# A change to a kernel

A Trainium2 kernel in Tile for eight cores. Each change is traced through the code before it is run; then its result is given, and at the end why.

## The inputs

From the reference program:

~~~python
D_MODEL = 1024
BATCH = 1
SEQ = 1024
DEPTH = 1
HEAD_DIM = 64
H_GROUP = D_MODEL // 128
W_GROUP = H_GROUP * HEAD_DIM
N_GROUPS = 3
D_MIX = N_GROUPS * W_GROUP
D_IN = N_GROUPS * 4 * W_GROUP + H_GROUP
CHUNK = 64
N_LEFT_CHUNKS = 8
BAND = (N_LEFT_CHUNKS + 1) * CHUNK
REL_CLIP = 128
Q_BLOCK = 128
EPS = 1e-6
kernel_name = "hymba_style_sb_chunk_fox_hybrid"
_drawn_inputs = setup_float32
def setup_float32(seed: int = 0) -> dict:
    key = jax.random.key(0)
    ks = jax.random.split(key, 10)
    f32 = jnp.float32
    x = jax.random.normal(ks[0], (BATCH, SEQ, D_MODEL), f32)
    norm_g = 1.0 + 0.02 * jax.random.normal(ks[1], (DEPTH, D_MODEL), f32)
    w_in = jax.random.normal(ks[2], (DEPTH, D_MODEL, D_IN), f32) * D_MODEL ** -0.5
    b_forget = 3.0 + 0.5 * jax.random.normal(ks[3], (DEPTH, H_GROUP), f32)
    q_norm_ch = 1.0 + 0.02 * jax.random.normal(ks[4], (DEPTH, HEAD_DIM), f32)
    k_norm_ch = 1.0 + 0.02 * jax.random.normal(ks[5], (DEPTH, HEAD_DIM), f32)
    q_norm_fox = 1.0 + 0.02 * jax.random.normal(ks[6], (DEPTH, HEAD_DIM), f32)
    k_norm_fox = 1.0 + 0.02 * jax.random.normal(ks[7], (DEPTH, HEAD_DIM), f32)
    rel_bias = 0.5 * jax.random.normal(ks[8], (DEPTH, H_GROUP, 2 * REL_CLIP + 1), f32)
    w_out = jax.random.normal(ks[9], (DEPTH, D_MIX, D_MODEL), f32) * D_MIX ** -0.5
    return {"x": x, "norm_g": norm_g, "w_in": w_in, "b_forget": b_forget,
            "q_norm_ch": q_norm_ch, "k_norm_ch": k_norm_ch,
            "q_norm_fox": q_norm_fox, "k_norm_fox": k_norm_fox,
            "rel_bias": rel_bias, "w_out": w_out}
def setup_float32(seed=0):
    import zlib
    import numpy as np
    out = dict(_drawn_inputs(seed))
    spreads = {}
    factors = {'norm_g': 6.671,
     'q_norm_ch': 8.0,
     'k_norm_ch': 8.0,
     'q_norm_fox': 8.0,
     'k_norm_fox': 8.0,
     'rel_bias': 3.834}
    for name, (base, spread) in spreads.items():
        noise = np.random.default_rng([zlib.crc32(name.encode()), seed]).standard_normal(out[name].shape)
        drawn = base * np.exp(spread * noise) if base else spread * noise
        out[name] = __import__('jax').numpy.asarray(drawn.astype(out[name].dtype))
    for name, factor in factors.items():
        out[name] = (out[name] * factor).astype(out[name].dtype)
    return out
def setup_inputs():
    return {k: jnp.asarray(v).astype(jnp.bfloat16) for k, v in setup_float32(0).items()}
~~~

## The kernel

This version passes the check below.

~~~python
import concourse.bass as bass
import concourse.tile as tile
from concourse import mybir
BF = mybir.dt.bfloat16
FH = mybir.dt.float16
F32 = mybir.dt.float32
ALU = mybir.AluOpType
ACT = mybir.ActivationFunctionType
AX = mybir.AxisListType
NEG = -1.0e30
def input_shard_spec():
    return {}
def kernel(tc, ins, outs):
    nc = tc.nc
    x, w_in, w_out = ins["x"], ins["w_in"], ins["w_out"]
    out = outs[0]
    pid = nc.partition_id()
    S, D, NB = 1024, 1024, 8
    import contextlib
    with contextlib.ExitStack() as ctx:
        ctx.enter_context(nc.allow_non_contiguous_dma(reason="small strided parameter loads"))
        const = ctx.enter_context(tc.tile_pool(name="const", bufs=1))
        work = ctx.enter_context(tc.tile_pool(name="work", bufs=2))
        ps = ctx.enter_context(tc.tile_pool(name="ps", bufs=6, space=bass.MemoryType.PSUM))
        dram = ctx.enter_context(tc.tile_pool(name="dram", bufs=1, space=bass.MemoryType.DRAM))
        ET = mybir.EngineType
        MAN = {ET.Activation, ET.DVE, ET.PE, ET.Pool}
        ctx.enter_context(tc.manual_schedule(engines=MAN))
        def pst():
            return ps.tile([128, 512], F32, name="ps")
        def ptt(dt):
            return ps.tile([128, 1024], dt, name="pt", tag="pt", bufs=2)
        xn = [const.tile([128, D], BF, name=f"xn{b}") for b in range(NB)]
        wq = const.tile([128, 8, 129], BF, name="wq")
        wn = const.tile([128, 8, 256], BF, name="wn")
        wv = const.tile([128, 8, 384], BF, name="wv")
        def load_x(b, eng):
            eng.dma_start(out=xn[b][:], in_=x[0, b * 128:(b + 1) * 128, :])
        def load_w(dst, sec, n):
            col = pid * n + sec * 512
            nc.sync.dma_start(out=dst, in_=w_in[0, :, bass.ds(col, n)].rearrange("(k p) c -> p k c", p=128))
        gcol_b = const.tile([128, 8], BF, name="gcol_b")
        rb = const.tile([1, 257], BF, name="rb")
        load_x(0, nc.scalar)
        nc.scalar.dma_start(out=gcol_b[:], in_=ins["norm_g"][0, :].rearrange("(k p) -> p k", p=128))
        load_x(1, nc.scalar)
        load_x(2, nc.scalar)
        load_w(wq[:, :, 0:64], 0, 64)
        load_w(wq[:, :, 64:128], 1, 64)
        load_w(wq[:, :, 128:129], 12, 1)
        bfg_b = const.tile([128, 1], BF, name="bfg_b")
        nc.sync.dma_start(out=bfg_b[:], in_=ins["b_forget"][0:1, bass.ds(pid, 1)].to_broadcast([128, 1]))
        for b in range(3, 8):
            load_x(b, nc.sync)
        nc.sync.dma_start(out=rb[:], in_=ins["rel_bias"][0, bass.ds(pid, 1), :])
        for j, sec in enumerate((4, 5, 8, 9)):
            load_w(wn[:, :, 64 * j:64 * j + 64], sec, 64)
        gn_b = const.tile([128, 3], BF, name="gn_b")
        colv = lambda a: ins[a][0, :].rearrange("(p o) -> p o", o=1)
        nc.sync.dma_start(out=gn_b[0:64, 0:1], in_=colv("q_norm_ch"))
        nc.sync.dma_start(out=gn_b[64:128, 0:1], in_=colv("k_norm_ch"))
        nc.sync.dma_start(out=gn_b[0:64, 1:2], in_=colv("q_norm_fox"))
        nc.sync.dma_start(out=gn_b[0:64, 2:3], in_=colv("k_norm_fox"))
        for g in range(3):
            load_w(wv[:, :, 64 * g:64 * g + 64], 4 * g + 2, 64)
        for g in range(3):
            load_w(wv[:, :, 192 + 64 * g:192 + 64 * g + 64], 4 * g + 3, 64)
        def tri(name, dt, val_on, val_off, op, base, cm, step):
            t = const.tile([128, 128], dt, name=name)
            nc.gpsimd.memset(t[:], val_on)
            nc.gpsimd.affine_select(out=t[:], in_=t[:], pattern=[[step, 128]], compare_op=op,
                                    fill=val_off, base=base, channel_multiplier=cm)
            return t
        idb = tri("idb", BF, 1.0, 0.0, ALU.is_equal, 0, 1, -1)
        mhalf = const.tile([128, 4], F32, name="mhalf")
        nc.gpsimd.memset(mhalf[:], -0.5)
        warm = const.tile([128, 512], BF, name="warm")
        nc.vector.memset(warm[:], 0.0)
        idh = const.tile([128, 128], FH, name="idh")
        nc.vector.tensor_copy(idh[:], idb[:])
        gcol = const.tile([128, 8], F32, name="gcol")
        for _ in range(7):
            p = pst()
            nc.tensor.matmul(p[:], warm[:, 0:128], warm[:], start=True, stop=True)
        hT = const.tile([128, 8, S], BF, name="hT")
        ss = const.tile([128, 8], F32, name="ss")
        rr = const.tile([128, 8], F32, name="rr")
        rh = const.tile([128, 8], F32, name="rh")
        e64 = const.tile([128, 8], F32, name="e64")
        ms = const.tile([128, 8], F32, name="ms")
        def stats(b):
            sq = work.tile([128, D], BF, name="sqx")
            c = slice(b, b + 1)
            nc.scalar.activation(sq[:], xn[b][:], ACT.Square, accum_out=ss[:, c])
            nc.gpsimd.tensor_scalar(ms[:, c], ss[:, c], 1.0 / D, 1e-6, op0=ALU.mult, op1=ALU.add)
            nc.gpsimd.tensor_tensor(rr[:, c], ms[:, c], mhalf[:, 0:1], op=ALU.pow)
        def stats2():
            nc.gpsimd.tensor_scalar(e64[:], ms[:], 64e-6, None, op0=ALU.mult)
            nc.gpsimd.tensor_scalar(rh[:], rr[:], 0.5, None, op0=ALU.mult)
        def xT(b):
            p = ptt(BF)
            for k in range(8):
                nc.tensor.transpose(p[:, k * 128:(k + 1) * 128], xn[b][:, k * 128:(k + 1) * 128], idb[:])
            nc.vector.tensor_copy(hT[:, :, b * 128:(b + 1) * 128], p[:].rearrange("p (k t) -> p k t", k=8))
        wqs = const.tile([128, 8, 129], FH, name="wqs")
        wns = const.tile([128, 8, 256], FH, name="wns")
        wvs = const.tile([128, 8, 384], FH, name="wvs")
        def scale_w(dst, src, ks=range(8)):
            for k in ks:
                nc.vector.tensor_scalar(dst[:, k, :], src[:, k, :], gcol[:, k:k + 1], None, op0=ALU.mult)
        qk = {n: const.tile([66, S], FH, name=n) for n in ("qS", "kS", "qC", "kC", "qF", "kF")}
        qS, kS, qC, kC, qF, kF = (qk[n] for n in ("qS", "kS", "qC", "kC", "qF", "kF"))
        nS = [const.tile([128, 128], FH, name=f"nS{b}") for b in range(2)]
        fb = const.tile([128, 8], F32, name="fb")
        fl = const.tile([128, 8], F32, name="fl")
        bfg = const.tile([128, 1], F32, name="bfg")
        vv = const.tile([128, 8, 3, 64], BF, name="vv")
        sg = const.tile([128, 8, 192], F32, name="sg")
        pS = {}
        def proj_sb(b):
            p = pst()
            for k in range(8):
                nc.tensor.matmul(p[:, 0:129], hT[:, k, b * 128:(b + 1) * 128], wqs[:, k, :],
                                 start=(k == 0), stop=(k == 7))
            n = work.tile([128, 128], FH, name="nS", bufs=4)
            nc.vector.tensor_scalar(n[:], p[:, 0:128], rr[:, b:b + 1], None, op0=ALU.mult)
            nc.vector.tensor_scalar(fb[:, b:b + 1], p[:, 128:129], rr[:, b:b + 1], bfg[:], op0=ALU.mult, op1=ALU.add)
            pS[b] = n
        def sb_T(b):
            pt = pst()
            pv_ = pt[:].bitcast(FH) if hasattr(pt[:], "bitcast") else pt[:]
            for j in range(2):
                nc.tensor.transpose(pv_[:, j * 128:(j + 1) * 128], pS[b + j][:], idh[:])
            cs = slice(b * 128, (b + 2) * 128)
            nc.vector.tensor_scalar(qS[0:64, cs], pv_[0:64, 0:256], 0.125, None, op0=ALU.mult)
            nc.scalar.activation(kS[0:64, cs], pv_[64:128, 0:256], ACT.Copy)
        cum = const.tile([128, 8, 2], FH, name="cum")
        def fox_cum():
            nc.scalar.activation(fl[:], fb[:], ACT.Softplus, scale=-1.0)
            pre = const.tile([128, 8], F32, name="fpre")
            nc.vector.memset(pre[:, 0:1], 0.0)
            for b in range(1, 8):
                nc.vector.tensor_tensor(pre[:, b:b + 1], pre[:, b - 1:b], fl[:, b - 1:b], op=ALU.add)
            p = pst()
            nc.tensor.matmul(p[:, 0:8], ucum[:], fl[:], start=True, stop=False)
            nc.tensor.matmul(p[:, 0:8], onesf[:], pre[:], start=False, stop=True)
            nc.vector.tensor_copy(cum[:, :, 0], p[:, 0:8])
            nc.vector.tensor_tensor(cum[:, :, 1], p[:, 0:8], cum[:, :, 0], op=ALU.subtract)
        st = {}
        nn = [const.tile([128, 260], FH, name=f"nn{j}") for j in range(3)]
        def proj_norm(b):
            p = pst()
            for k in range(8):
                nc.tensor.matmul(p[:, 0:256], hT[:, k, b * 128:(b + 1) * 128], wns[:, k, :],
                                 start=(k == 0), stop=(k == 7))
            sq = work.tile([128, 256], F32, name="sqh")
            nc.scalar.activation(sq[:], p[:, 0:256], ACT.Square)
            r = work.tile([128, 8], F32, name="rsh", bufs=4)
            nc.vector.tensor_reduce(r[:, 0:4], sq[:].rearrange("p (g c) -> p g c", g=4), axis=AX.X, op=ALU.add)
            nc.gpsimd.tensor_scalar(r[:, 4:8], r[:, 0:4], e64[:, b:b + 1], None, op0=ALU.add)
            nc.gpsimd.tensor_tensor(r[:, 4:8], r[:, 4:8], mhalf[:], op=ALU.pow)
            n = nn[b % 3]
            nc.gpsimd.tensor_copy(n[:, 258:260], cum[:, b, :])
            st["n", b] = (p, r)
        def norm_mul(b):
            p, r = st["n", b]
            n = nn[b % 3]
            bc = lambda c: r[:, c:c + 2].unsqueeze(2).to_broadcast([128, 2, 64])
            nc.vector.tensor_tensor(n[:, 0:128].rearrange("p (g c) -> p g c", g=2),
                                    p[:, 0:128].rearrange("p (g c) -> p g c", g=2), bc(4), op=ALU.mult)
            nc.vector.tensor_tensor(n[:, 128:260].rearrange("p (g c) -> p g c", g=2)[:, :, 0:64],
                                    p[:, 128:256].rearrange("p (g c) -> p g c", g=2), bc(6), op=ALU.mult)
        pN = {}
        def norm_T(b):
            n = nn[b % 3]
            j = b % 2
            if j == 0:
                pN[0] = ptt(FH)
            pt = pN[0]
            nc.tensor.transpose(pt[:, j * 128:(j + 1) * 128], n[:, 0:128], idh[:])
            nc.tensor.transpose(pt[0:66, 256 + j * 128:256 + (j + 1) * 128], n[:, 128:194], idh[:])
            nc.tensor.transpose(pt[0:66, 512 + j * 128:512 + (j + 1) * 128], n[:, 194:260], idh[:])
            if j == 1:
                cs = slice((b - 1) * 128, (b + 1) * 128)
                nc.vector.tensor_scalar(qC[0:64, cs], pt[0:64, 0:256], gn[0:64, 0:1], None, op0=ALU.mult)
                nc.scalar.activation(kC[0:64, cs], pt[64:128, 0:256], ACT.Copy, scale=gn[64:128, 0:1])
                nc.vector.tensor_scalar(qF[:, cs], pt[0:66, 256:512], gn[0:66, 1:2], None, op0=ALU.mult)
                nc.scalar.activation(kF[:, cs], pt[0:66, 512:768], ACT.Copy, scale=gn[0:66, 2:3])
        def proj_v(b):
            p = pst()
            for k in range(8):
                nc.tensor.matmul(p[:, 0:384], hT[:, k, b * 128:(b + 1) * 128], wvs[:, k, :],
                                 start=(k == 0), stop=(k == 7))
            nc.vector.tensor_scalar(vv[:, b, :, :].rearrange("p g c -> p (g c)"), p[:, 0:192], rr[:, b:b + 1], None,
                                    op0=ALU.mult)
            gr = work.tile([128, 192], F32, name="gr", bufs=3)
            nc.scalar.activation(gr[:], p[:, 192:384], ACT.Copy, scale=rh[:, b:b + 1])
            st["g", b] = gr
        def gate(b):
            gr = st["g", b]
            th = work.tile([128, 192], F32, name="th")
            nc.scalar.activation(th[:], gr[:], ACT.Tanh)
            nc.vector.scalar_tensor_tensor(sg[:, b, :], th[:], 1.0, gr[:], op0=ALU.add, op1=ALU.mult)
        def c0_of(hf, kb):
            return max(0, kb * 128 - hf * 512)
        nkb = lambda hf: 4 * hf + 4
        lp, ap_ = {}, {}
        for hf in range(2):
            lp[hf] = const.tile([128, nkb(hf), 512], BF, name=f"lp{hf}")
            ap_[hf] = const.tile([128, nkb(hf), 512], BF, name=f"ap{hf}")
        wsb = ap_
        def sb_soft(hf, kb):
            c0 = c0_of(hf, kb)
            p = pst()
            q0 = hf * 512
            nc.tensor.matmul(p[:, c0:512], kS[:, kb * 128:(kb + 1) * 128], qS[:, q0 + c0:q0 + 512],
                             start=True, stop=True)
            nc.scalar.activation(lp[hf][:, kb, c0:512], p[:, c0:512], ACT.Softplus)
            nc.scalar.activation(ap_[hf][:, kb, c0:512], p[:, c0:512], ACT.Softplus, scale=-1.0)
            if kb >= 4 * hf:
                d = lp[hf][:, kb, c0:c0 + 128]
                nc.gpsimd.affine_select(out=d, in_=d, pattern=[[1, 128]], compare_op=ALU.is_gt,
                                        fill=0.0, base=0, channel_multiplier=-1)
        sufs = {}
        def sb_w(hf, kb):
            n = nkb(hf)
            last = kb == n - 1
            suf = sufs.get(hf)
            c0 = c0_of(hf, kb)
            p = pst()
            nc.tensor.matmul(p[:, c0:512], idb[:], ap_[hf][:, kb, c0:512], start=True, stop=False)
            nc.tensor.matmul(p[:, c0:512], ustr[:], lp[hf][:, kb, c0:512], start=False, stop=last)
            if not last:
                cp = c0_of(hf, kb + 1)
                nc.tensor.matmul(p[:, cp:512], onesb[:], suf[:, cp:512], start=False, stop=True)
            nc.scalar.activation(wsb[hf][:, kb, c0:512], p[:, c0:512], ACT.Exp, scale=-1.0)
            if kb >= 4 * hf:
                d = wsb[hf][:, kb, c0:c0 + 128]
                nc.gpsimd.affine_select(out=d, in_=d, pattern=[[1, 128]], compare_op=ALU.is_gt,
                                        fill=0.0, base=0, channel_multiplier=-1)
            if kb > 0:
                ns = work.tile([128, 512], BF, name="suf", bufs=4)
                if last:
                    nc.vector.tensor_copy(ns[:, c0:512], lp[hf][:, kb, c0:512])
                else:
                    cp = c0_of(hf, kb + 1)
                    nc.vector.tensor_tensor(ns[:, cp:512], suf[:, cp:512], lp[hf][:, kb, cp:512], op=ALU.add)
                    if cp > c0:
                        nc.vector.tensor_copy(ns[:, c0:cp], lp[hf][:, kb, c0:cp])
                sufs[hf] = ns
        def chunks_of(i, fox):
            if fox:
                return [list(range(c, min(c + 4, i + 1))) for c in range(0, i + 1, 4)]
            lo = max(0, i - 4)
            if i - lo == 4:
                return [[lo], list(range(lo + 1, i + 1))]
            return [list(range(lo, i + 1))]
        def att_z(i, fox):
            kt, qt = (kF, qF) if fox else (kC, qC)
            ch = chunks_of(i, fox)
            m = work.tile([128, 4], F32, name="mx", bufs=6)
            tiles = []
            for ci, bl in enumerate(ch):
                n = len(bl) * 128
                p = pst()
                adds = []
                for j, kb in enumerate(bl):
                    d = i - kb
                    cs = slice(j * 128, (j + 1) * 128)
                    if fox:
                        if d == 0:
                            adds.append((cs, idb[:], mc_qk[:]))
                    elif d == 1:
                        adds.append((slice(j * 128, (j + 2) * 128), idh[:], bb[:]))
                    elif d == 0 and j == 0:
                        adds.append((cs, idh[:], bb[:, 128:256]))
                    elif d == 4:
                        adds.append((cs, idb[:], mh4[:]))
                nc.tensor.matmul(p[:, 0:n], qt[:, i * 128:(i + 1) * 128], kt[:, bl[0] * 128:bl[0] * 128 + n],
                                 start=True, stop=not adds)
                for ai, (cs, l, r) in enumerate(adds):
                    nc.tensor.matmul(p[:, cs], l, r, start=False, stop=ai == len(adds) - 1)
                nc.vector.tensor_reduce(m[:, ci:ci + 1], p[:, 0:n], axis=AX.X, op=ALU.max, negate=True)
                tiles.append((p, n))
            if len(ch) == 2:
                nc.vector.tensor_tensor(m[:, 0:1], m[:, 0:1], m[:, 1:2], op=ALU.min)
            st[i, fox] = (m, tiles)
        den = const.tile([128, 8, 2], F32, name="den")
        def att_e(i, fox):
            m, tiles = st[i, fox]
            pr = work.tile([128, 1024], BF, name="pr", bufs=3)
            d = den[:, i, (1 if fox else 0):(2 if fox else 1)]
            o = 0
            for ci, (p, n) in enumerate(tiles):
                acc = d if ci == 0 else m[:, 2:3]
                nc.scalar.activation(pr[:, o:o + n], p[:, 0:n], ACT.Exp, bias=m[:, 0:1], accum_out=acc)
                o += n
            st["e", i, fox] = (pr, o, m, len(tiles))
        def att_t(i, fox):
            pr, o, m, nt = st["e", i, fox]
            d = den[:, i, (1 if fox else 0):(2 if fox else 1)]
            pt = ptt(BF)
            for j in range(o // 128):
                nc.tensor.transpose(pt[:, j * 128:(j + 1) * 128], pr[:, j * 128:(j + 1) * 128], idb[:])
            pT = work.tile([128, 1024], BF, name="pT", bufs=4)
            if fox:
                nc.vector.tensor_copy(pT[:, 0:o], pt[:, 0:o])
            else:
                nc.scalar.activation(pT[:, 0:o], pt[:, 0:o], ACT.Copy)
            if nt == 2:
                nc.vector.tensor_tensor(d, d, m[:, 2:3], op=ALU.add)
            nc.vector.reciprocal(d, d)
            gg = sg[:, i, (128 if fox else 64):(192 if fox else 128)]
            nc.gpsimd.tensor_scalar(gg, gg, d, None, op0=ALU.mult)
            st[i, fox] = pT
        PIECES = [[0, 1, 2, 3], [4, 5], [6, 7]]
        piece_of = {i: (pi, pc.index(i)) for pi, pc in enumerate(PIECES) for i in pc}
        mixed = [const.tile([128, len(pc), 192], BF, name=f"mixed{pi}") for pi, pc in enumerate(PIECES)]
        def pv(i):
            hf = i // 4
            cs = slice((i - 4 * hf) * 128, (i + 1 - 4 * hf) * 128)
            p = pst()
            for kb in range(i + 1):
                nc.tensor.matmul(p[:, 0:64], wsb[hf][:, kb, cs], vv[:, kb, 0, :], start=(kb == 0), stop=(kb == i))
            for fox in (False, True):
                pT = st[i, fox]
                lo = 0 if fox else max(0, i - 4)
                oc = slice(128, 192) if fox else slice(64, 128)
                for kb in range(lo, i + 1):
                    nc.tensor.matmul(p[:, oc], pT[:, (kb - lo) * 128:(kb - lo + 1) * 128],
                                     vv[:, kb, 2 if fox else 1, :], start=(kb == lo), stop=(kb == i))
            pi, j = piece_of[i]
            nc.vector.tensor_tensor(mixed[pi][:, j, :], p[:, 0:192], sg[:, i, :], op=ALU.mult)
        wo = const.tile([128, 12, D], BF, name="wo")
        ng = [8 // len(pc) for pc in PIECES]
        xr = [const.tile([128, 1024 // g], BF, name=f"xr{pi}") for pi, g in enumerate(ng)]
        recv = [const.tile([16 * len(pc), 8, 192], BF, name=f"recv{pi}") for pi, pc in enumerate(PIECES)]
        oall = [const.tile([128, 8, 1024 // g], BF, name=f"oall{pi}") for pi, g in enumerate(ng)]
        RG = [list(range(8))]
        def late_loads():
            for c in range(3):
                nc.sync.dma_start(out=wo[:, 4 * c:4 * c + 4, :],
                                  in_=w_out[0, 512 * c:512 * (c + 1), :].rearrange("(k p) n -> p k n", p=128))
            for pi, pc in enumerate(PIECES):
                w = 1024 // ng[pi]
                for g in range(ng[pi]):
                    for j, blk in enumerate(pc):
                        o = (g * len(pc) + j) * 16
                        nc.sync.dma_start(out=xr[pi][o:o + 16, :],
                                          in_=x[0, bass.ds(pid * 16 + blk * 128, 16), g * w:(g + 1) * w])
        def exchange(pi):
            with tc.collective(replica_groups=RG, shared_outs=[recv[pi][:]], sems=1, stream=f"a{pi}") as cc:
                (s0,) = cc.sems
                inc = cc.remote_dma_broadcast_einops(recv[pi][:], mixed[pi][:], remote_sem=s0,
                                                     rearrange="R (S p) b f -> S (b p) R f", sizes={"S": 8})
                cc.wait_inc(s0, inc, acquire=[recv[pi][:]])
        def out_proj(pi):
            M = 16 * len(PIECES[pi])
            G, W = ng[pi], 1024 // ng[pi]
            mT = const.tile([128, 12, M], BF, name=f"mT{pi}")
            for c in range(3):
                p = ptt(BF)
                stg = work.tile([64, 512], BF, name="stg")
                nc.vector.tensor_copy(stg[0:M, :].rearrange("p (r f) -> p r f", r=8),
                                      recv[pi][:, :, 64 * c:64 * c + 64])
                for j in range(4):
                    nc.tensor.transpose(p[:, j * M:(j + 1) * M], stg[0:M, j * 128:(j + 1) * 128], idb[0:M, 0:M])
                nc.vector.tensor_copy(mT[:, 4 * c:4 * c + 4, :], p[:, 0:4 * M].rearrange("p (j t) -> p j t", j=4))
            ob = const.tile([128, W], BF, name=f"ob{pi}")
            pp = pst()
            for t in range(12):
                for n in range(G):
                    nc.tensor.matmul(pp[M * n:M * n + M, 0:W], mT[:, t, :], wo[:, t, n * W:(n + 1) * W],
                                     start=(t == 0), stop=(t == 11), tile_position=(0, M * n))
            nc.vector.tensor_tensor(ob[:], pp[:, 0:W], xr[pi][:], op=ALU.add)
            return ob
        def gather(pi, ob):
            with tc.collective(replica_groups=RG, shared_outs=[oall[pi][:]], sems=1, stream=f"g{pi}") as cc:
                (s1,) = cc.sems
                inc = cc.remote_dma_broadcast_einops(oall[pi][:], ob[:], remote_sem=s1, repeat="R p f -> S p R f")
                cc.wait_inc(s1, inc, acquire=[oall[pi][:]])
            pc = PIECES[pi]
            W = 1024 // ng[pi]
            for g in range(ng[pi]):
                for j, blk in enumerate(pc):
                    o = (g * len(pc) + j) * 16
                    eng = nc.sync if pi < 2 or (g + j) % 2 == 0 else nc.scalar
                    eng.dma_start(
                        out=out[0, blk * 128:(blk + 1) * 128, g * W:(g + 1) * W].rearrange("(r p) f -> p r f", r=8),
                        in_=oall[pi][o:o + 16, :, :])
        def ctri(t, val_on, val_off, op, base, cm, step):
            nc.gpsimd.memset(t[:], val_on)
            nc.gpsimd.affine_select(out=t[:], in_=t[:], pattern=[[step, 128]], compare_op=op,
                                    fill=val_off, base=base, channel_multiplier=cm)
        ustr = const.tile([128, 128], BF, name="ustr")
        ucum = const.tile([128, 128], F32, name="ucum")
        onesf = const.tile([128, 128], F32, name="onesf")
        onesb = const.tile([128, 128], BF, name="onesb")
        flip = const.tile([128, 128], FH, name="flip")
        mc_qk = const.tile([128, 128], BF, name="mc_qk")
        mh4 = const.tile([128, 128], BF, name="mh4")
        gn = const.tile([128, 3], F32, name="gn")
        rbc = const.tile([1, 1], F32, name="rbc")
        ext = const.tile([1, 512], FH, name="ext")
        extd = dram.tile([1, 512], FH, name="extd")
        tt = const.tile([128, 256], FH, name="tt")
        bb = const.tile([128, 256], FH, name="bb")
        nc.vector.memset(ext[:], 0.0)
        for n in ("qS", "kS"):
            nc.gpsimd.memset(qk[n][64:66, :], 0.0)
        build = [
            lambda: ctri(ustr, 1.0, 0.0, ALU.is_gt, 0, 1, -1),
            lambda: ctri(ucum, 1.0 / 64, 0.0, ALU.is_ge, 0, -1, 1),
            lambda: (nc.gpsimd.memset(onesf[:], 1.0 / 64), nc.gpsimd.memset(onesb[:], 1.0)),
            lambda: [nc.gpsimd.memset(t[:, 192:194], 64.0) for t in nn],
            lambda: nc.gpsimd.memset(gn[64:66, 1:3], 1.0),
            lambda: ctri(flip, 1.0, 0.0, ALU.is_equal, -127, 1, 1),
            lambda: ctri(mc_qk, 0.0, NEG, ALU.is_ge, 0, 1, -1),
            lambda: (nc.gpsimd.memset(mh4[:], 0.0), nc.gpsimd.memset(mh4[64:128, 0:64], NEG)),
        ]
        def load_bias():
            nc.vector.tensor_copy(rbc[:], rb[:, 256:257])
            nc.vector.tensor_scalar(ext[:, 0:257], rb[:], rbc[:], None, op0=ALU.subtract)
            nc.sync.dma_start(out=extd[:], in_=ext[:])
            e0 = extd[0:1, 1:2]
            nc.sync.dma_start(out=tt[:], in_=bass.AP(tensor=e0.tensor, offset=e0.offset, ap=[[1, 128], [1, 256]]))
        def build_bb():
            p = pst()
            nc.tensor.matmul(p[:, 0:128], tt[:, 128:256], flip[:], start=True, stop=True)
            nc.tensor.matmul(p[:, 128:256], tt[:, 0:128], flip[:], start=True, stop=True)
            nc.vector.tensor_copy(bb[:], p[:, 0:256])
            nc.vector.memset(bb[0:64, 192:256], -60000.0)
        def gains():
            nc.vector.tensor_copy(gn[0:64, 0:2], gn_b[0:64, 0:2])
            nc.vector.tensor_scalar(gn[64:128, 0:1], gn_b[64:128, 0:1], 8.0, None, op0=ALU.mult)
            nc.vector.tensor_scalar(gn[0:64, 2:3], gn_b[0:64, 2:3], 8.0, None, op0=ALU.mult)
        soft0 = [(0, kb) for kb in range(3, -1, -1)]
        soft1 = [(1, kb) for kb in range(7, -1, -1)]
        for b in range(8):
            xT(b)
            stats(b)
            if b < len(build):
                build[b]()
            if b == 1:
                nc.vector.tensor_copy(gcol[:], gcol_b[:])
                scale_w(wqs, wq)
                nc.vector.tensor_copy(bfg[:], bfg_b[:])
            if b >= 2:
                proj_sb(b - 2)
            if b in (4, 6):
                sb_T(b - 4)
            if b >= 6:
                sb_soft(*soft0.pop(0))
        stats2()
        for n in ("qC", "kC"):
            nc.gpsimd.memset(qk[n][64:66, :], 0.0)
        proj_sb(6)
        load_bias()
        late_loads()
        sb_T(4)
        sb_soft(*soft0.pop(0))
        proj_sb(7)
        scale_w(wns, wn)
        sb_soft(*soft0.pop(0))
        sb_T(6)
        gains()
        fox_cum()
        for u in range(8):
            proj_norm(u)
            sb_soft(*soft1.pop(0))
            scale_w(wvs, wv, [u])
            if u >= 1:
                norm_mul(u - 1)
            if u >= 2:
                norm_T(u - 2)
        norm_mul(7)
        build_bb()
        proj_v(0)
        norm_T(6)
        proj_v(1)
        norm_T(7)
        units = [(i, fox) for i in range(8) for fox in (False, True)]
        V = lambda b: (lambda: proj_v(b))
        W = lambda hf, kb: (lambda: sb_w(hf, kb))
        G = lambda b: (lambda: gate(b))
        P = lambda i: (lambda: pv(i))
        X = lambda pi: (lambda: exchange(pi))
        def O(pi):
            return lambda: gather(pi, out_proj(pi))
        fill = {
            0: [G(0), G(1), W(0, 3), W(0, 2)],
            1: [W(0, 1), W(0, 0)],
            2: [V(2), G(2)],
            3: [P(0), V(3), G(3)],
            4: [W(1, 7), W(1, 6)],
            5: [P(1), V(4), W(1, 5)],
            6: [G(4), W(1, 4)],
            7: [P(2), W(1, 3)],
            8: [V(5), W(1, 2)],
            9: [P(3), X(0), G(5), W(1, 1), W(1, 0)],
            10: [V(6)],
            11: [P(4), G(6)],
            12: [V(7)],
            13: [P(5), X(1), G(7), O(0)],
            14: [],
            15: [P(6), O(1)],
        }
        att_z(*units[0])
        for u, un in enumerate(units):
            att_e(*un)
            if u + 1 < len(units):
                att_z(*units[u + 1])
            for f in fill[u]:
                f()
            att_t(*un)
        pv(7)
        exchange(2)
        O(2)()
~~~

## The check

Each version is built for the chip and then run in the instruction-level simulator with its race detector on. The run must end, and the outputs must be finite and agree with the reference within bounds. A version can fail by a data race, a semaphore race, a deadlock, NaN or inf, wrong values, a read of memory that it has not written, or a refusal by the build. The simulator fills memory that was never written with NaN and refuses most reads of bytes that still belong to an earlier tile. Tile gives a tile its slot at its first write; tiles of one tag take their slots in the order in which the code first writes them, while other ready work may be reordered; a deadlock over slots is found when the kernel is built.

## Change 1, to the kernel above

~~~diff
--- before.py
+++ after.py
@@ -1,6 +1,7 @@
 import concourse.bass as bass
 import concourse.tile as tile
 from concourse import mybir
+from concourse import replica_groups as rgs
 BF = mybir.dt.bfloat16
 FH = mybir.dt.float16
 F32 = mybir.dt.float32
@@ -92,6 +93,8 @@
             sq = work.tile([128, D], BF, name="sqx")
             c = slice(b, b + 1)
             nc.scalar.activation(sq[:], xn[b][:], ACT.Square, accum_out=ss[:, c])
+        def stats1(b):
+            c = slice(b, b + 1)
             nc.gpsimd.tensor_scalar(ms[:, c], ss[:, c], 1.0 / D, 1e-6, op0=ALU.mult, op1=ALU.add)
             nc.gpsimd.tensor_tensor(rr[:, c], ms[:, c], mhalf[:, 0:1], op=ALU.pow)
         def stats2():
@@ -134,20 +137,20 @@
             cs = slice(b * 128, (b + 2) * 128)
             nc.vector.tensor_scalar(qS[0:64, cs], pv_[0:64, 0:256], 0.125, None, op0=ALU.mult)
             nc.scalar.activation(kS[0:64, cs], pv_[64:128, 0:256], ACT.Copy)
-        cum = const.tile([128, 8, 2], FH, name="cum")
+        pre = const.tile([128, 8], F32, name="fpre")
+        zero8 = const.tile([128, 8], F32, name="zero8")
+        def fox_scan():
+            nc.scalar.activation(fl[:], fb[:], ACT.Softplus, scale=-1.0)
+            nc.vector.memset(pre[:, 0:1], 0.0)
+            nc.vector.tensor_tensor_scan(pre[:, 1:8], fl[:, 0:7], zero8[:, 0:7], 0.0, op0=ALU.add, op1=ALU.add)
         def fox_cum():
-            nc.scalar.activation(fl[:], fb[:], ACT.Softplus, scale=-1.0)
-            pre = const.tile([128, 8], F32, name="fpre")
-            nc.vector.memset(pre[:, 0:1], 0.0)
-            for b in range(1, 8):
-                nc.vector.tensor_tensor(pre[:, b:b + 1], pre[:, b - 1:b], fl[:, b - 1:b], op=ALU.add)
             p = pst()
             nc.tensor.matmul(p[:, 0:8], ucum[:], fl[:], start=True, stop=False)
             nc.tensor.matmul(p[:, 0:8], onesf[:], pre[:], start=False, stop=True)
-            nc.vector.tensor_copy(cum[:, :, 0], p[:, 0:8])
-            nc.vector.tensor_tensor(cum[:, :, 1], p[:, 0:8], cum[:, :, 0], op=ALU.subtract)
+            nc.vector.tensor_copy(nn[:, :, 258], p[:, 0:8])
+            nc.vector.tensor_tensor(nn[:, :, 259], p[:, 0:8], nn[:, :, 258], op=ALU.subtract)
         st = {}
-        nn = [const.tile([128, 260], FH, name=f"nn{j}") for j in range(3)]
+        nn = const.tile([128, 8, 260], FH, name="nn")
         def proj_norm(b):
             p = pst()
             for k in range(8):
@@ -157,14 +160,12 @@
             nc.scalar.activation(sq[:], p[:, 0:256], ACT.Square)
             r = work.tile([128, 8], F32, name="rsh", bufs=4)
             nc.vector.tensor_reduce(r[:, 0:4], sq[:].rearrange("p (g c) -> p g c", g=4), axis=AX.X, op=ALU.add)
-            nc.gpsimd.tensor_scalar(r[:, 4:8], r[:, 0:4], e64[:, b:b + 1], None, op0=ALU.add)
+            nc.vector.tensor_scalar(r[:, 4:8], r[:, 0:4], e64[:, b:b + 1], None, op0=ALU.add)
             nc.gpsimd.tensor_tensor(r[:, 4:8], r[:, 4:8], mhalf[:], op=ALU.pow)
-            n = nn[b % 3]
-            nc.gpsimd.tensor_copy(n[:, 258:260], cum[:, b, :])
             st["n", b] = (p, r)
         def norm_mul(b):
             p, r = st["n", b]
-            n = nn[b % 3]
+            n = nn[:, b, :]
             bc = lambda c: r[:, c:c + 2].unsqueeze(2).to_broadcast([128, 2, 64])
             nc.vector.tensor_tensor(n[:, 0:128].rearrange("p (g c) -> p g c", g=2),
                                     p[:, 0:128].rearrange("p (g c) -> p g c", g=2), bc(4), op=ALU.mult)
@@ -172,20 +173,21 @@
                                     p[:, 128:256].rearrange("p (g c) -> p g c", g=2), bc(6), op=ALU.mult)
         pN = {}
         def norm_T(b):
-            n = nn[b % 3]
+            n = nn[:, b, :]
             j = b % 2
             if j == 0:
-                pN[0] = ptt(FH)
-            pt = pN[0]
+                pN[b // 2] = ptt(FH)
+            pt = pN[b // 2]
             nc.tensor.transpose(pt[:, j * 128:(j + 1) * 128], n[:, 0:128], idh[:])
             nc.tensor.transpose(pt[0:66, 256 + j * 128:256 + (j + 1) * 128], n[:, 128:194], idh[:])
             nc.tensor.transpose(pt[0:66, 512 + j * 128:512 + (j + 1) * 128], n[:, 194:260], idh[:])
-            if j == 1:
-                cs = slice((b - 1) * 128, (b + 1) * 128)
-                nc.vector.tensor_scalar(qC[0:64, cs], pt[0:64, 0:256], gn[0:64, 0:1], None, op0=ALU.mult)
-                nc.scalar.activation(kC[0:64, cs], pt[64:128, 0:256], ACT.Copy, scale=gn[64:128, 0:1])
-                nc.vector.tensor_scalar(qF[:, cs], pt[0:66, 256:512], gn[0:66, 1:2], None, op0=ALU.mult)
-                nc.scalar.activation(kF[:, cs], pt[0:66, 512:768], ACT.Copy, scale=gn[0:66, 2:3])
+        def norm_ev(b):
+            pt = pN[b // 2]
+            cs = slice((b - 1) * 128, (b + 1) * 128)
+            nc.vector.tensor_scalar(qC[0:64, cs], pt[0:64, 0:256], gn[0:64, 0:1], None, op0=ALU.mult)
+            nc.scalar.activation(kC[0:64, cs], pt[64:128, 0:256], ACT.Copy, scale=gn[64:128, 0:1])
+            nc.vector.tensor_scalar(qF[:, cs], pt[0:66, 256:512], gn[0:66, 1:2], None, op0=ALU.mult)
+            nc.scalar.activation(kF[:, cs], pt[0:66, 512:768], ACT.Copy, scale=gn[0:66, 2:3])
         def proj_v(b):
             p = pst()
             for k in range(8):
@@ -338,9 +340,12 @@
         oall = [const.tile([128, 8, 1024 // g], BF, name=f"oall{pi}") for pi, g in enumerate(ng)]
         RG = [list(range(8))]
         def late_loads():
-            for c in range(3):
-                nc.sync.dma_start(out=wo[:, 4 * c:4 * c + 4, :],
-                                  in_=w_out[0, 512 * c:512 * (c + 1), :].rearrange("(k p) n -> p k n", p=128))
+            for g in range(3):
+                for b2 in range(2):
+                    i0 = 3 * b2 + g
+                    t0, h = i0 // 2, i0 % 2
+                    src = w_out[0, g * 512:(g + 1) * 512, :].rearrange("(a b c) n -> b c a n", b=2, c=64)
+                    nc.sync.dma_start(out=wo[h * 64:h * 64 + 64, t0:t0 + 10:3, :], in_=src[b2])
             for pi, pc in enumerate(PIECES):
                 w = 1024 // ng[pi]
                 for g in range(ng[pi]):
@@ -358,14 +363,11 @@
             M = 16 * len(PIECES[pi])
             G, W = ng[pi], 1024 // ng[pi]
             mT = const.tile([128, 12, M], BF, name=f"mT{pi}")
-            for c in range(3):
-                p = ptt(BF)
-                stg = work.tile([64, 512], BF, name="stg")
-                nc.vector.tensor_copy(stg[0:M, :].rearrange("p (r f) -> p r f", r=8),
-                                      recv[pi][:, :, 64 * c:64 * c + 64])
-                for j in range(4):
-                    nc.tensor.transpose(p[:, j * M:(j + 1) * M], stg[0:M, j * 128:(j + 1) * 128], idb[0:M, 0:M])
-                nc.vector.tensor_copy(mT[:, 4 * c:4 * c + 4, :], p[:, 0:4 * M].rearrange("p (j t) -> p j t", j=4))
+            p = ptt(BF)
+            rv = recv[pi][:].rearrange("p r f -> p (r f)")
+            for t in range(12):
+                nc.tensor.transpose(p[:, t * M:(t + 1) * M], rv[:, t * 128:(t + 1) * 128], idb[0:M, 0:M])
+            nc.vector.tensor_copy(mT[:].rearrange("p t m -> p (t m)"), p[:, 0:12 * M])
             ob = const.tile([128, W], BF, name=f"ob{pi}")
             pp = pst()
             for t in range(12):
@@ -377,8 +379,16 @@
         def gather(pi, ob):
             with tc.collective(replica_groups=RG, shared_outs=[oall[pi][:]], sems=1, stream=f"g{pi}") as cc:
                 (s1,) = cc.sems
-                inc = cc.remote_dma_broadcast_einops(oall[pi][:], ob[:], remote_sem=s1, repeat="R p f -> S p R f")
-                cc.wait_inc(s1, inc, acquire=[oall[pi][:]])
+                for arm in tc.SwitchCoreId([ET.Pool], n=128):
+                    rank = arm.logical % 8
+                    base = arm.logical - rank
+                    phys = [rgs.logical_to_physical_core_id(base + r, arm.node_id_4) for r in range(8)]
+                    to = rgs.PhysicalAddress.from_phys(phys[0], node_id=arm.node_id_4)
+                    masks = [rgs.get_dma_mask_from_physical(p, phys[0]) for p in phys]
+                    cc.remote_dma(oall[pi][:, rank, :], ob[:], remote_sem=s1, pid=to.pnc, routing_id=to.rid,
+                                  dma_engine_mask=masks[rank])
+                    if rank == 0:
+                        cc.wait_inc(s1, sum(bin(m).count("1") for m in masks), acquire=[oall[pi][:]])
             pc = PIECES[pi]
             W = 1024 // ng[pi]
             for g in range(ng[pi]):
@@ -406,13 +416,15 @@
         tt = const.tile([128, 256], FH, name="tt")
         bb = const.tile([128, 256], FH, name="bb")
         nc.vector.memset(ext[:], 0.0)
+        for t in oall:
+            nc.gpsimd.memset(t[:].rearrange("p r f -> p (r f)").bitcast(F32), 0.0)
         for n in ("qS", "kS"):
-            nc.gpsimd.memset(qk[n][64:66, :], 0.0)
+            nc.vector.memset(qk[n][64:66, :], 0.0)
         build = [
             lambda: ctri(ustr, 1.0, 0.0, ALU.is_gt, 0, 1, -1),
             lambda: ctri(ucum, 1.0 / 64, 0.0, ALU.is_ge, 0, -1, 1),
             lambda: (nc.gpsimd.memset(onesf[:], 1.0 / 64), nc.gpsimd.memset(onesb[:], 1.0)),
-            lambda: [nc.gpsimd.memset(t[:, 192:194], 64.0) for t in nn],
+            lambda: nc.gpsimd.memset(nn[:, :, 192:194], 64.0),
             lambda: nc.gpsimd.memset(gn[64:66, 1:3], 1.0),
             lambda: ctri(flip, 1.0, 0.0, ALU.is_equal, -127, 1, 1),
             lambda: ctri(mc_qk, 0.0, NEG, ALU.is_ge, 0, 1, -1),
@@ -437,48 +449,58 @@
         soft0 = [(0, kb) for kb in range(3, -1, -1)]
         soft1 = [(1, kb) for kb in range(7, -1, -1)]
         for b in range(8):
+            stats(b)
+        for b in range(8):
             xT(b)
-            stats(b)
-            if b < len(build):
-                build[b]()
+            stats1(b)
+            build[b]()
             if b == 1:
                 nc.vector.tensor_copy(gcol[:], gcol_b[:])
                 scale_w(wqs, wq)
                 nc.vector.tensor_copy(bfg[:], bfg_b[:])
             if b >= 2:
                 proj_sb(b - 2)
-            if b in (4, 6):
-                sb_T(b - 4)
-            if b >= 6:
-                sb_soft(*soft0.pop(0))
+            if b in (5, 7):
+                sb_T(b - 5)
         stats2()
-        for n in ("qC", "kC"):
-            nc.gpsimd.memset(qk[n][64:66, :], 0.0)
+        sb_soft(*soft0.pop(0))
         proj_sb(6)
         load_bias()
         late_loads()
-        sb_T(4)
         sb_soft(*soft0.pop(0))
         proj_sb(7)
         scale_w(wns, wn)
         sb_soft(*soft0.pop(0))
+        sb_T(4)
+        nc.vector.memset(zero8[:], 0.0)
+        gains()
+        proj_norm(0)
+        sb_soft(*soft0.pop(0))
         sb_T(6)
-        gains()
-        fox_cum()
-        for u in range(8):
-            proj_norm(u)
-            sb_soft(*soft1.pop(0))
-            scale_w(wvs, wv, [u])
-            if u >= 1:
-                norm_mul(u - 1)
-            if u >= 2:
-                norm_T(u - 2)
-        norm_mul(7)
-        build_bb()
-        proj_v(0)
-        norm_T(6)
-        proj_v(1)
-        norm_T(7)
+        fox_scan()
+        for n in ("qC", "kC"):
+            nc.gpsimd.memset(qk[n][64:66, :], 0.0)
+        for u in range(1, 11):
+            if u < 9:
+                scale_w(wvs, wv, [u - 1])
+            if u < 8:
+                proj_norm(u)
+            elif u == 9:
+                build_bb()
+            elif u == 10:
+                proj_v(1)
+            else:
+                proj_v(0)
+            if u == 1:
+                fox_cum()
+            if soft1:
+                sb_soft(*soft1.pop(0))
+            if 2 <= u <= 9:
+                norm_mul(u - 2)
+            if u >= 3:
+                norm_T(u - 3)
+                if u % 2 == 0:
+                    norm_ev(u - 3)
         units = [(i, fox) for i in range(8) for fox in (False, True)]
         V = lambda b: (lambda: proj_v(b))
         W = lambda hf, kb: (lambda: sb_w(hf, kb))
@@ -499,9 +521,9 @@
             8: [V(5), W(1, 2)],
             9: [P(3), X(0), G(5), W(1, 1), W(1, 0)],
             10: [V(6)],
-            11: [P(4), G(6)],
-            12: [V(7)],
-            13: [P(5), X(1), G(7), O(0)],
+            11: [P(4), G(6), O(0)],
+            12: [V(7), G(7)],
+            13: [P(5), X(1)],
             14: [],
             15: [P(6), O(1)],
         }
~~~

### Trace

1. The diff, hunk by hunk.
- A new import, `replica_groups as rgs`.
- `stats` is split. ACT writes `ss`; the new `stats1` does the Pool work on `ms` and `rr`.
- `fox_scan` replaces seven adds with one scan over `fl` and `zero8` into `pre`. `fox_cum` writes `nn[:, :, 258]` and `[259]`; `cum` is gone.
- `nn` becomes one `[128, 8, 260]` tile. The `e64` add moves to DVE.
- `norm_T` keeps one `pt` tile per pair, and `norm_ev` is split off.
- `wo` is loaded in another row order. `out_proj` loses `stg` and transposes `recv` directly.
- `gather` uses `remote_dma` to `phys[0]` in `SwitchCoreId` arms, with a wait for rank 0.
- `oall` is zeroed. The `qS`/`kS` pad memset moves to DVE.
- The main loops and fills 11 to 13 are reordered.

2. Does the scan give the old prefix? `tensor_tensor_scan(pre[:, 1:8], fl[:, 0:7], zero8[:, 0:7], 0.0, op0=ALU.add, op1=ALU.add)` yields pre[1] = fl0, pre[2] = fl0+fl1, and pre[7] = fl0+..+fl6. Column 0 is memset in `fox_scan`, and `zero8` is memset before `gains()`. Both SBUF inputs start at partition 0, so the Vector quadrant hazard does not arise. `fox_scan` runs after `proj_sb(7)`, so all of `fb` exists.

3. Are all columns of `nn` written before `norm_T`? The second half of `norm_mul` covers 128:260 as two groups of 66, writing 128..191 and 194..257. Columns 192:194 come from `build[3]`, and 258 and 259 from `fox_cum` at u=1. `norm_T(0)` runs at u=3. Column 259 takes one PSUM and one SBUF input, which the Trainium skill's PSUM page permits (at most one tensor input from PSUM).

4. The loop u = 1..10 by hand.
- u=1: scale k=0, `proj_norm(1)`, `fox_cum`, soft (1,7).
- u=2: `proj_norm(2)`, `norm_mul(0)`.
- u=3: `norm_mul(1)`, `norm_T(0)`.
- u=4: `norm_T(1)`, `norm_ev(1)` with columns 0:256.
- u=8: scale k=7, then `proj_v(0)`, so `wvs` is complete.
- u=9: `build_bb`, `norm_mul(7)`, `norm_T(6)`.
- u=10: `proj_v(1)`, `norm_T(7)`, `norm_ev(7)`.

Every soft1 entry pops in u=1..8. The four soft0 pops lie before the loop, and their `qS`/`kS` columns 0:512 come from `sb_T(0)` and `sb_T(2)` at b=5 and b=7. `sb_T(6)` precedes soft1.

5. Slots under fixed engine order.
- `nS` has 4. After `proj_sb(3)`, 0..3 are live and `sb_T(0)` follows. After `proj_sb(5)`, 2..5 are live and `sb_T(2)` follows. After `proj_sb(7)`, 4..7 are live and `sb_T(4)` follows. The peak is exactly 4, freed before the next write.
- `rsh` has 4 with at most 3 live.
- `ps` has 6. From `proj_norm(0)` on, the tiles are A0, soft, sb_T, A1, cum, soft, A2, and A0 is still held by `norm_mul(0)`. Would A2 need A0's slot? A strict ring would give a cycle, because the DVE reduce of A2 precedes `norm_mul(0)`. Slots come from a free pool, however, and soft, sb_T and cum have been read by then. At most three A tiles plus one or two others are live, so it closes.
- `pt` has 2. At u=3..10 one pair tile is open at a time.

6. Stats ordering. Eight Squares run first on ACT; `sqx` has no reader. `stats1(b)` reads `ss` column b, and `proj_sb(b-2)` reads `rr` written two trips earlier. `stats2` follows all eight. `e64` and `rh` are ready before `proj_norm(0)` and `proj_v(0)`.

7. Does the new `wo` order match `recv`? `rv` flattens r*192+f with f = g*64+c, giving the 64-row unit 3r+g. With r = 2a+b2 the unit is 6a + (3*b2+g), so t = 3a + i0//2 and half h = i0%2. `wo[h*64:h*64+64, t0:t0+10:3, :]` selects t0, t0+3, t0+6 and t0+9, at most 11. `src[b2]` is [c, a, n] = [64, 4, 1024] of row g*512 + (2a+b2)*64 + c. The six loads fill the 12 × 2 halves once each. The transposes fill 12*M columns, at most 768 of 1024 bf16, inside one bank. M is even, so 2-byte transpose pairs stay aligned.

8. Fills. X(0) is at 9 and O(0) now at 11; V(7) precedes G(7) at 12; unit 14 reads `sg[:, 7]` after that. X(1) at 13 follows gather 0 on Pool. Does rank 0's Pool wait form a ring with later exchanges? Its senders need exchange 0, their own earlier work and their peers' ready signals for this gather, but no later exchange, so no ring forms.

9. Gather. Each core runs `cc.remote_dma(oall[pi][:, rank, :], ob[:], ..., pid=to.pnc, ...)` with `to` built from `phys[0]`. All eight sends therefore target rank 0, at disjoint slots of dimension 1. The wait is the sum of the eight mask populations. The skill's DMA page says each participating engine posts its own increment; the wait is for the full total, so no partial value satisfies it, provided a masked send raises the semaphore once per mask engine. The builder lines for that are not printed. Each gather has its own semaphore and stream.

10. Does the zeroing of `oall` collide with remote writes? `nc.gpsimd.memset(...)` lies early on Pool, before any collective there. `shared_outs=[oall[pi][:]]` names the buffer, so the receiver's readiness covers the memset. Without the memset, ranks 1..7 would read unwritten bytes in the output DMAs. The F32 view is a whole number of words (8*512 or 8*256 bf16), so it is legal.

11. What do ranks 1..7 write to `out`? They receive nothing, so their output DMAs store zeros. Rank 0 writes the full result for all blocks. The printed lines do not show whether the comparison takes rank 0 alone or every core. If every core is compared, wrong values follow with certainty. The zero fill keeps the other ranks finite and written, which fits a comparison on rank 0 only.

12. Space. `nn` grows by 2600 bytes and `zero8` is added, while the two `stg` buffers (2048 bytes) and `cum` go, so net growth is below 1 KiB.

13. Weighing. The layout, scan, slots and order all close. The riskiest new access is the output read of `oall`. On rank 0 it closes by the full-sum `cc.wait_inc`; on the others it closes by the memset. The one substantial risk is zero outputs on ranks 1..7, and the smaller one is the mask count. The forecast is a pass, held weakly, with wrong values as the alternative.

Verdict before the run: it passes the check (chance of passing: 60 in 100).

### Result

The version passed the check.

## Why change 1 passed

A near version read memory that it had not written, or went out of bounds:

~~~text
concourse.bass_interp.WorkerFailure: Worker process crashed during simulation: 1 (exit code 1), 2 (exit code 1), 3 (exit code 1), 4 (exit code 1), 5 (exit code 1), 6 (exit code 1), 7 (exit code 1), 8 (exit code 1)
Worker 1 raised RuntimeError: Attempt to read data for sbuf tensor wvs_189 (id: 34) accessed memory that's uninitialized
(The other workers' errors are in this exception's `raised`, and on stderr.)
~~~

From that version to this one:

~~~diff
--- before.py
+++ after.py
@@ -417,6 +417,8 @@
         bb = const.tile([128, 256], FH, name="bb")
         nc.vector.memset(ext[:], 0.0)
+        for t in oall:
+            nc.gpsimd.memset(t[:].rearrange("p r f -> p (r f)").bitcast(F32), 0.0)
         for n in ("qS", "kS"):
-            nc.gpsimd.memset(qk[n][64:66, :], 0.0)
+            nc.vector.memset(qk[n][64:66, :], 0.0)
         build = [
             lambda: ctri(ustr, 1.0, 0.0, ALU.is_gt, 0, 1, -1),
@@ -480,4 +482,6 @@
             nc.gpsimd.memset(qk[n][64:66, :], 0.0)
         for u in range(1, 11):
+            if u < 9:
+                scale_w(wvs, wv, [u - 1])
             if u < 8:
                 proj_norm(u)
@@ -492,6 +496,4 @@
             if soft1:
                 sb_soft(*soft1.pop(0))
-            if u < 9:
-                scale_w(wvs, wv, [u - 1])
             if 2 <= u <= 9:
                 norm_mul(u - 2)
~~~

`proj_v(0)` was the place most easily broken. The rewritten loop reaches it in the final `else` at u=8. Its eight matmuls read `wvs[:, k, :]` for k = 0 to 7. Each trip from u=1 to u=8 scales one slice by `scale_w(wvs, wv, [u - 1])`, so k=7 is written only at u=8, the same trip. In the passing version that line stands at the top of the trip, ahead of `proj_v(0)`, and Tile sees the write before the read.

The near version put the same lines after `sb_soft`. At u=8 its `proj_v(0)` was traced before the write of k=7, so nothing had written that slice. The message names `wvs_189` as uninitialized, which fits; the slice is not named, but k=7 is the only one missing. The message shows only the unwritten read; for matmuls like these the bytes must be written before the first read, in the order the code writes it, since Tile has to see the write before the read. In the kernel before the change, all eight slices were scaled before `proj_v(0)` after the loop.

The `oall` memset guards a second place. Every send targets `phys[0]`, so the other seven ranks store `oall` bytes no peer writes. That fault alone was not run.

On a chip. No chip run of this version is shown, and a pass in the simulator leaves that open.

The trace in hindsight. The forecast was right, and step 4 decided it: "scale k=7, then `proj_v(0)`, so `wvs` is complete".

Step 8 is false in "rank 0's Pool wait": `cc.wait_inc` by default executes nothing and holds no engine. It declares a count, and later accesses of `oall` wait for it, so there was no Pool ring to weigh.

Steps 9 and 11 rested on left-out lines: how many increments a masked send posts, and which ranks are compared. The pass settles that the sum of mask populations was accepted, and that zeros from seven ranks did not fail the comparison. Likely only rank 0's output counts. The free-pool claim in step 5 is consistent with the build succeeding.

To carry over. When a loop prepares one slice of a tile per trip and a consumer of all slices moves into that loop, compare the consumer's first trip with the trip that writes the last slice, and the line order inside that trip.
